# A change to a kernel

A Trainium2 kernel in raw Bass. Each change is traced through the code before it is run; then its result is given, and at the end why.

## The inputs

From the reference program:

~~~python
D_MODEL = 1024
BATCH = 1
SEQ = 512
DEPTH = 1
DEC_BATCH = 8
DEC_SEQ = 4
PAST_LEN = 256
PAGE_SIZE = 128
MIX_WIDTH = D_MODEL
ATTN_WIDTH = MIX_WIDTH // 2
SSM_WIDTH = MIX_WIDTH - ATTN_WIDTH
DIFF_HEAD_DIM = 64
N_DIFF_HEADS = ATTN_WIDTH // (2 * DIFF_HEAD_DIM)
SSM_GROUP = 16
N_SSM_GROUPS = SSM_WIDTH // SSM_GROUP
SSM_STATE = 64
N_MEM = 256
N_MEM_HEADS = 4
MEM_HEAD_DIM = D_MODEL // N_MEM_HEADS
D_FF = -(-8 * D_MODEL // (3 * 256)) * 256
IN_COLS = 3 * ATTN_WIDTH + SSM_WIDTH
Q_BLOCK = 128
RMS_EPS = 1e-6
DT_MIN = 1e-3
DT_MAX = 1e-1
kernel_name = "hybrid_diffattn_s5_memory_decoder_step"
~~~

The reference program's inputs, by name, type and shape:

~~~text
x_prompt: float32 [1, 512, 1024]
x_sample: float32 [8, 4, 1024]
mem_prompt: float32 [1, 256, 1024]
cache_k: float32 [1, 20, 128, 4, 128]
cache_v: float32 [1, 20, 128, 4, 128]
page_table: int32 [8, 2]
state_ssm_re: float32 [1, 8, 32, 64]
state_ssm_im: float32 [1, 8, 32, 64]
cache_mem_k: float32 [1, 8, 256, 4, 256]
cache_mem_v: float32 [1, 8, 256, 4, 256]
g_mix_pre: float32 [1, 1024]
g_mix_post: float32 [1, 1024]
w_in: float32 [1, 1024, 2048]
lam_q1: float32 [1, 64]
lam_k1: float32 [1, 64]
lam_q2: float32 [1, 64]
lam_k2: float32 [1, 64]
g_subln: float32 [1, 128]
ssm_lam_re: float32 [1, 32, 64]
ssm_lam_im: float32 [1, 32, 64]
ssm_log_dt: float32 [1, 32]
ssm_b_re: float32 [1, 32, 64, 16]
ssm_b_im: float32 [1, 32, 64, 16]
ssm_c_re: float32 [1, 32, 16, 64]
ssm_c_im: float32 [1, 32, 16, 64]
ssm_d: float32 [1, 32, 16]
w_glu: float32 [1, 512, 512]
g_ssm_out: float32 [1, 512]
w_out: float32 [1, 1024, 1024]
g_mem_pre: float32 [1, 1024]
g_mem_post: float32 [1, 1024]
g_mem_kv: float32 [1, 1024]
w_mq: float32 [1, 1024, 1024]
w_mk: float32 [1, 1024, 1024]
w_mv: float32 [1, 1024, 1024]
w_mo: float32 [1, 1024, 1024]
g_ffn_pre: float32 [1, 1024]
g_ffn_post: float32 [1, 1024]
w_gate: float32 [1, 1024, 2816]
w_up: float32 [1, 1024, 2816]
w_down: float32 [1, 2816, 1024]
~~~

## The kernel

This version passes the check below. Parts that the changes do not touch are left out, as marked.

~~~python
import math
import numpy as np
import concourse.bass as bass
from concourse import mybir
from concourse.alu_op_type import AluOpType as ALU
from contextlib import ExitStack
F32 = mybir.dt.float32
F32R = mybir.dt.float32r
I32 = mybir.dt.int32
ACT = mybir.ActivationFunctionType
AX_X = mybir.AxisListType.X
P = 128
D = 1024
KT = D // P
NP_TOK = 512
DB, DT = 8, 4
NS_TOK = DB * DT
TOK = NP_TOK + NS_TOK
HALF = TOK // 2
PAGES, PAGE = 2, 128
PAST = PAGES * PAGE
NH, HD = 4, 64
NMEM, MH, MD = 256, 4, 256
NG, GH, SP_ = 32, 16, 64
CT_N = NG * SP_ // P
SF = NG * GH // P
CH = 4
NBLK = NP_TOK // CH
NB = TOK // CH
DFF = 2816
FT = DFF // P
EPS = 1e-6
LAM_INIT = 0.8 - 0.6 * math.exp(-0.3 * 0)
# ... lines 34 to 39 stand in the diff
N_LAM_LOADS = 4 + 1
SLOPES = [2.0 ** (-8.0 * (h + 1) / NH) for h in range(NH)]
G_MIX_PRE, G_MIX_POST, G_MEM_PRE, G_MEM_POST, G_MEM_KV, G_FFN_PRE, G_FFN_POST = range(0, 56, 8)
G_SSM, SSM_D, G_SUB, LAM_RE, LAM_IM, N_PAR = 56, 60, 64, 65, 81, 97
ALIBI_W = NP_TOK
DEC_W = PAST + NS_TOK
RING = 8
GROUP = 4
def shape_tables():
    ident = np.eye(P, dtype=np.float32)
    ones = np.ones((P, P), np.float32)
    p = np.arange(P)[:, None]
    x = np.arange(ALIBI_W)[None, :]
    dist = (p + (NP_TOK - P) - x).astype(np.float32)
    alibi = np.stack([np.where(dist >= 0, -s * dist, NEG) for s in SLOPES], 1).astype(np.float32)
    dec = np.full((P, 2, DEC_W), NEG, np.float32)
    sel = np.zeros((P, 2), np.float32)
    for r in range(P):
        h, q = (r % 16) // 4, r % 4
        sel[r, (r % 32) // 16] = 1.0
        for t in range(2):
            b = 4 * t + r // 32
            dec[r, t, :PAST] = -SLOPES[h] * (PAST + q - np.arange(PAST)).astype(np.float32)
            for j in range(q + 1):
                dec[r, t, PAST + b * DT + j] = -SLOPES[h] * float(q - j)
    return {"t_ident": ident, "t_ones": ones, "t_alibi": alibi, "t_dec": dec, "t_sel": sel}
def build(nc, A, O):
    ctx = ExitStack()
    sems = {}
    def sem(name):
        if name not in sems:
            sems[name] = ctx.enter_context(nc.semaphore(name))
        return sems[name]
    S = sem
    base = [16512]
    def at(name, shape, dtype, off):
        return nc.alloc_sbuf_tensor_at(name, shape, dtype, offset=off)
# ... lines 77 to 90 left out
    TMP = take(4 * TOKB)
# ... lines 92 to 99 left out
    small = at("small", [P, 64], F32, take(256))
# ... lines 101 to 117 left out
    h_root = at("h_root", [P, 5 * NH], F32, TMP + 512)
# ... lines 119 to 207 left out
    def bank(i):
        return pall[:, i, :]
# ... lines 210 to 253 left out
    def sevens(n):
        return sum(not classic(x) for x in range(n))
    def hi_made(n, i):
        return sum(len(pieces(x)) for x in range(n)) + list(pieces(n)).index(i) + 1
# ... lines 258 to 270 left out
    def group_end(d):
        return 1 + max(n for n, (what, at_, _) in enumerate(sev) if what == "down" and at_[0] == d)
# ... lines 273 to 294 left out
    def g_batch(p, i):
        return sum(len(batches(x)) for x in range(p)) + i + 1
# ... lines 297 to 307 left out
    def sev_tiles(n):
        what, at_, _ = sev[n]
        if what == "down":
            return z_down[:, 2 * at_[1], :], z_down[:, 2 * at_[1] + 1, :]
        if what == "up":
            return sq[:, 0, :], sq[:, 1, :]
        return gate_tile(at_, 0), gate_tile(at_, 1)
    def input_made(t):
        return x_sum_f[:, 2, 0] if t == 1 else x_sum_f[:, t, 1]
    def gate_tile(p, m):
        return gate_odd[m][:] if p % 2 else tt[:, m, :]
    H0, H1 = slice(0, HALF), slice(HALF, TOK)
    J_W_IN = 0
    J_GLU = J_W_IN + 16
    J_OUT = J_GLU + 4
    J_MK = J_OUT + 8
    J_MV = J_MK + 8
    J_MQ = J_MV + 8
    J_MO = J_MQ + 8
    J_FFN = J_MO + 16
    assert J_FFN % 2 == 0
    def used(n):
        if n <= U_OUT - 1:
            return J_W_IN + 2 * (n + 1) if n < U_GLU else J_OUT
        if n < U_MO:
            return J_OUT + 2 * (n - U_OUT + 1)
        return J_MO + (6, 8, 14, 16)[n - U_MO]
    NORMS = [("ssmn", SF), ("n1", KT), ("n2", KT), ("n3", 2 * KT), ("n4", 2 * KT), ("n5", KT)]
    SPLIT, RESID, HALVED = ("ssmn", "n2", "n4"), ("n1", "n3"), ("n3", "n4")
    def counted(name, what, n):
        before = NORMS[:[x for x, _ in NORMS].index(name)]
        if name == "n3" and what in ("sq", "add"):
            return S("n3_" + what), n
        if what in ("sq", "add"):
            n += sum(t - (what == "add") * (2 if x in HALVED else 1) for x, t in before if x != "n3")
        elif what in ("hi", "lo"):
            n += sum(t for x, t in before if x in SPLIT)
# ... lines 345 to 351 stand in the diff
        return slice(a * HALF, (a + 1) * HALF)
    def half_adds(i):
        return sum(1 for k, _ in HALF_ORDER[:i + 1] if k)
    def n3_add_after(i):
        return counted("n3", "add", half_adds(i if HALF_ORDER[i][0] else i + 1))
    CHUNK = HALF // 4
    def columns(name, a):
        c = 8 * (name == "n4") + 4 * a
        return small[0:CHUNK, c:c + 4]
    def n4_add_after(a, k):
        return counted("n4", "add", 7 * a + max(1, k))
    READS_RSTD = {"n2": counted("n1", "y", KT), "n1": (S("subln_t"), NH)}
    ATT = [(h, i) for h in range(NH) for i in range(4)]
    MATT = [(h, i) for h in range(MH) for i in range(4)]
    SQ_ACT, SQ_DVE = (0, 1, 4), (2, 3)
    XS_ACT, XS_DVE = (0, 4), (1, 2, 3)
    X_BANKS = (4, 6) * (KT // 2)
    order = [("par", 0), ("main", 0), ("mats_c", 0), ("main", 1), ("main", 2), ("mats_b", 0), ("mats_b", 1), ("main", 3),
             ("fir", 0), ("main", 4), ("s5s", 0), ("main", 5), ("s5s", 1), ("main", 6), ("s5y", 0), ("s5s", 2), ("m7", 0),
             ("s5y", 1), ("s5s", 3), ("m7", 1), ("vtr", 0), ("ktr", 0), ("vtr", 1), ("ktr", 1), ("s5y", 2)]
    for t in range(2, 5):
        order += [("vtr", t), ("ktr", t)]
    order += [("y1", f) for f in range(SF - 1)]
    order += [("s5y", 3), ("y1", SF - 1), ("s5_end", 0), ("att", 0), ("exp", 0), ("glu", 0), ("glu", 1), ("att", 1), ("exp", 1), ("atd", 0), ("glu", 2)]
    between = {2: [("glu", 3), ("dkt", 0), ("dkt", 1)], 3: [("dkt", 2), ("dkt", 3), ("ssm_sum", 0)],
               4: [("ssm_root", 0), ("dkt", 4), ("dkt", 5), ("ssm_rows", 0), ("dkt", 6), ("dkt", 7)],
               5: [("ssm_t", 0), ("ssm_t", 1), ("dks", 0), ("dkt", 8), ("ssm_t", 2), ("ssm_t", 3), ("dkt", 9)],
               6: [("ssm_l", 0), ("dsm", 0), ("dkt", 10), ("dkt", 11)], 7: [("dsc", 0), ("dpt", 0), ("dkt", 12), ("dkt", 13)],
               8: [("dpe", 0), ("dv", 0), ("dkt", 14), ("dkt", 15)], 9: [("do", 0), ("dot", 0), ("dks", 1), ("hsum", 0), ("first_out", 0)],
               10: [("dsm", 1)], 11: [("dsc", 1), ("dpt", 1), ("hsum", 1)], 12: [("dpe", 1), ("dv", 1), ("out_hi", 0)],
               13: [("do", 1)], 14: [("dot", 1)], 15: [("hsum", 2)], 16: [("out_s5", 0)]}
    for n in range(2, len(ATT) + 2):
        if n < len(ATT):
            order.append(("att", n))
        if n % 4 == 2 and n > 4:
            order.append(("attv", n // 4 - 1))
        order += between.get(n, [])
# ... lines 389 to 424 left out
    act_own, dve_own = S("act_own"), S("dve_own")
# ... lines 426 to 428 left out
    def _(sp_eng):
# ... lines 430 to 475 left out
        for kind, n in order:
# ... lines 477 to 524 left out
            elif kind == "ssm_root":
# ... lines 526 to 565 left out
        for n, (what, at_, np_) in enumerate(sev):
# ... lines 567 to 569 left out
            if what == "down":
                k0 = 2 * GROUP * at_[0]
                src = down[:, k0:k0 + 2 * np_, at_[1] * 256:(at_[1] + 1) * 256]
            else:
                src = (gate if what == "gate" else up)[:, :, at_ * 256:(at_ + 1) * 256]
# ... lines 575 to 593 left out
    def _(pool):
# ... lines 595 to 617 left out
        for k in range(1, SF):
            e.wait_ge(*counted("ssmn", "sq", k + 1))
            if k == 1:
                e.tensor_tensor(sqacc[:], sq[:, 0, :], sq[:, 1, :], ALU.add).then_inc(S("norm_add"), 1)
            else:
                e.wait_ge(*counted("ssmn", "add", k - 1))
# ... lines 624 to 662 left out
    def _(act):
        e = act
        own = [0]
        def done(ins):
            own[0] += 1
            ins.then_inc(act_own, 1)
            e.wait_ge(act_own, own[0])
# ... lines 670 to 678 left out
        def hi_ahead(n):
            while todo[0] <= min(n, U_FFN - 1):
                _, kts, cols = units[todo[0]]
                split_hi(todo[0], kts, cols)
                todo[0] += 1
        def square_glu(k):
            e.wait_ge(S("y2"), k + 1)
            if k >= 2:
                e.wait_ge(*counted("ssmn", "add", k - 1))
            e.activation(sq[:, k % 2, :], uT[:, k, :], ACT.Square, scale=0.5 * (SF * P) ** -0.5).then_inc(S("norm_sq"), 1)
        def gained(name, before, gbase, between=lambda k: None):
            for k in range(KT):
                if k:
                    between(k)
                e.wait_ge(*counted(before, "y", k + 1))
# ... lines 694 to 703 left out
        def root(name):
            e.wait_ge(*counted(name, "sum", 1))
            if name in READS_RSTD:
                e.wait_ge(*READS_RSTD[name])
            e.activation(two(rstd[:]), halves(6), ACT.Sqrt, bias=small[:, EPS_COL:EPS_COL + 1]).then_inc(S("norm_root"), 1)
# ... lines 709 to 739 left out
        e.activation(small[:, 60:61], small[:, EPS_COL:EPS_COL + 1], ACT.Sqrt)
# ... lines 741 to 745 left out
        e.activation(small[:, 8:12], small[:, 8:12], ACT.Sqrt)
        e.activation(small[0:NS_TOK, 12:13], small[0:NS_TOK, 12:13], ACT.Sqrt).then_inc(S("x_root"), 1)
# ... lines 748 to 783 left out
        for kind, n in order:
# ... lines 785 to 848 left out
            elif kind == "exp":
# ... lines 850 to 852 left out
                for c in range(2):
                    ins = e.activation(a_s[:, n % 2, c, 0:nk], a_s[:, n % 2, c, 0:nk], ACT.Exp,
                                       bias=small[:, 28 + 2 * (n % 2) + c:29 + 2 * (n % 2) + c],
# ... lines 856 to 862 left out
                e.activation(fin[:, 1, :], bank(2)[:, 256:512], ACT.Copy).then_inc(S("fin_ready"), 1)
            elif kind == "y1":
                e.wait_ge(S("yssm"), n + 1)
                e.wait_ge(S("s5_h"), 2 * SF)
                e.activation(y1_hi[:, n, :], uT[:, n, :], ACT.Copy).then_inc(S("y1_hi"), 1)
            elif kind == "dkt":
                b, g = n // 2, n % 2
                e.wait_ge(S("dkT_full"), n + 1)
                if n == 8:
                    e.wait_ge(S("ds_done"), 1)
                e.activation(d_kT[b % 4][:, 2 * g:2 * g + 2, :], bank(6 + g).rearrange("p (a b) -> p a b", a=2), ACT.Copy)\
                    .then_inc(S("dkT_done"), 1)
            elif kind == "dsm":
                e.wait_ge(S("ds_max"), n + 1)
                e.activation(d_p[:, n, :], d_p[:, n, :], ACT.Exp, bias=small[:, D_NM + n:D_NM + n + 1],
                             accum_out=small[:, D_L + n:D_L + n + 1]).then_inc(S("ds_exp"), 1)
            elif kind == "do":
                e.wait_ge(S("dv_done"), n + 1)
                e.activation(d_o[:, n, :], bank(4), ACT.Copy).then_inc(S("do_out"), 1)
            elif kind == "subln":
                e.wait_ge(S("subln_sum"), NH + 1)
                e.activation(h_root[:, 0:16], bank(7)[:, 320:336], ACT.Sqrt, bias=small[:, EPS_COL:EPS_COL + 1]).then_inc(S("subln_root"), 1)
                e.activation(h_root[0:NS_TOK, 16:20], bank(7)[0:NS_TOK, 336:340], ACT.Sqrt, bias=small[0:NS_TOK, EPS_COL:EPS_COL + 1])\
                    .then_inc(S("subln_root"), 1)
                for h in range(NH):
                    e.wait_ge(S("subln_t"), h + 1)
                    e.activation(att_hi[:, h, :], tt[:, h % 2, :], ACT.Copy, scale=small[:, 27:28]).then_inc(S("subln_hi"), 1)
            elif kind == "hsumd":
                e.activation(small[:, 60:61], small[:, EPS_COL:EPS_COL + 1], ACT.Sqrt)
                e.wait_ge(S("dT_out"), 2)
                e.activation(sq_dec[:], oT[:, :, NP_TOK:TOK], ACT.Square, scale=P ** -0.5).then_inc(S("subln_sq"), 1)
            elif kind == "glu":
                m = n
                if m >= 2:
                    e.wait_ge(S("y2"), m - 1)
                e.wait_ge(acc_full, J_GLU + m + 1)
                e.activation(two(tt[:, m % 2, :]), acc(J_GLU + m), ACT.Tanh, scale=0.5).then_inc(acc_out, 1)
                if m:
# ... lines 901 to 910 stand in the diff
            elif kind == "out_hi":
                hi_ahead(U_OUT + 1)
            elif kind == "mem_a":
                e.wait_ge(mem_in, 16)
                for t in range(2):
                    e.activation(mem_sq[:, t, :], mem_nat[:, t, :], ACT.Square, accum_out=small[:, t:t + 1]).then_inc(S("x_ss"), 1)
                e.wait_ge(S("x_eps_ms"), 3 + 1)
                e.activation(small[:, 8:10], small[:, 8:10], ACT.Sqrt).then_inc(S("x_root"), 1)
                e.wait_ge(S("x_rstd"), 2 + 1)
                for t in range(2):
                    e.activation(mem_nat[:, t, :], mem_nat[:, t, :], ACT.Copy, scale=small[:, 16 + t:17 + t]).then_inc(S("ms_ready"), 1)
            elif kind == "mem_t":
                k = n
                e.wait_ge(S("mT_full"), k + 1)
                e.activation(mn_hi[:, k, :], bank(6 + k % 2)[:, 0:NMEM], ACT.Copy,
                             scale=par[:, G_MEM_KV + k:G_MEM_KV + k + 1]).then_inc(S("mn_hi"), 1)
            elif kind == "out":
                k = n
                if k in (2, 4, 6):
                    hi_ahead(U_OUT + k // 2 + 1)
                evac_squared("n1", J_OUT + k + 1, J_OUT + k, k, z[:, k, :], G_MIX_POST)
        hi_ahead(U_MK + 1)
        root("n1")
        def memory_tokens(pr, t):
            e.wait_ge(acc_full, J_MK + 4 * pr + 2 + t + 1)
            e.activation((mk_tok if pr < 2 else mv_tok)[:, t, (pr % 2) * 512:(pr % 2 + 1) * 512], bank(2 * (pr % 2) + t), ACT.Copy)\
                .then_inc(acc_out, 1 if t else 3)
        def keys_turned(g):
            e.wait_ge(S("mkt_full"), g + 1)
            e.activation(mkT[:, 4 * (g // 2):4 * (g // 2) + 4, (g % 2) * P:(g % 2 + 1) * P],
                         bank(6 + g % 2).rearrange("p (c n) -> p c n", c=4), ACT.Copy).then_inc(S("mkt_ready"), 1)
        def memory_unit(u):
            if u % 2:
                memory_tokens(u // 2, 0)
            hi_ahead(U_MK + u + 2)
            if u % 2:
                memory_tokens(u // 2, 1)
# ... lines 948 to 956 left out
        root("n2")
        for n_ in range(3):
            hi_ahead(U_MQ + n_ + 1)
        for kind, n in mem_order:
            if kind == "ma":
# ... lines 962 to 964 left out
                e.activation(m_p[:, n % 4, :], bank(4 + n % 2)[:, 0:NMEM], ACT.Exp, scale=MD ** -0.5,
                             bias=small[:, 28 + n % 4:29 + n % 4], accum_out=small[:, 32 + n % 4:33 + n % 4]).then_inc(S("att_exp"), 1)
# ... lines 967 to 975 left out
            elif kind == "dsm":
                e.wait_ge(S("ds_max"), 2 + 1)
                for t in range(2):
                    e.activation(dm_p[:, t, :], bank(3)[:, t * NMEM:(t + 1) * NMEM], ACT.Exp, scale=MD ** -0.5,
                                 bias=small[:, D_NM + t:D_NM + t + 1], accum_out=small[:, D_L + t:D_L + t + 1]).then_inc(S("ds_exp"), 1)
# ... lines 981 to 995 left out
        def root_half(name, src, a):
            e.wait_ge(*counted(name, "sum", a + 1))
            e.activation(columns(name, a), src[0:CHUNK, 300:304], ACT.Sqrt, bias=small[0:CHUNK, EPS_COL:EPS_COL + 1]).then_inc(S("norm_root"), 1)
# ... lines 999 to 1011 left out
        for i in range(13):
# ... lines 1013 to 1019 left out
            elif i == 11:
                e.activation(small[:, 60:61], small[:, EPS_COL:EPS_COL + 1], ACT.Sqrt)
# ... lines 1022 to 1066 left out
        def sev_copy(n, i):
            what, at_, _ = sev[n]
            if what == "down" and at_[0] or classic(n):
                return
            if i == 0:
                if what == "gate" and at_ > 1:
                    e.wait_ge(S("g_made"), 3 * (at_ - 1))
                elif what == "up":
                    e.wait_ge(S("g_made"), 3 * (at_ - 1) + 2)
                elif what == "down" and at_[1] == 0:
# ... lines 1077 to 1132 left out
        for n, (what, at_, np_) in enumerate(sev):
            if n < 2:
                continue
            before, p = sev[n - 1][:2]
# ... lines 1137 to 1149 left out
            if before == "gate":
                silu(p, 0)
                silu(p, 1)
            elif before == "up" and n > 2:
                g_hi(p, 1 if plain(p) else 0)
            sev_copy(n, 1)
            sev_copy(n, 2)
            if n == 2:
                g_hi(p, 0)
            if before == "up" and plain(p):
                g_hi(p, 2)
            for i in range(1, 6):
                sev_hi(n + 1, i)
            if what == "up" and plain(at_):
                g_hi(at_, 0)
            sev_hi(n + 1, 6)
            w_copy(n + 2)
        e.wait_ge(*counted("n5", "sum", 1))
        e.activation(small[:, Y_RSTD:Y_RSTD + 4], bank(4)[:, 0:4], ACT.Sqrt).then_inc(S("norm_root"), 1)
        e.activation(small[0:NS_TOK, Y_RSTD + 4:Y_RSTD + 5], bank(4)[0:NS_TOK, 4:5], ACT.Sqrt).then_inc(S("norm_root"), 1)
    @block.vector
    def _(dve):
        e = dve
        own = [0]
        def done(ins):
            own[0] += 1
            ins.then_inc(dve_own, 1)
            e.wait_ge(dve_own, own[0])
        def mul(out, a, b):
            return e.tensor_tensor(out, a, b, ALU.mult)
        def add(out, a, b):
            return e.tensor_tensor(out, a, b, ALU.add)
        def sub(out, a, b):
            return e.tensor_tensor(out, a, b, ALU.subtract)
        def add_square(name, k):
            e.wait_ge(*counted(name, "sq", k + 1))
            if k == 1:
                add(sqacc[:], sq[:, 0, :], sq[:, 1, :]).then_inc(S("norm_add"), 1)
            else:
                e.wait_ge(*counted(name, "add", k - 1))
                add(sqacc[:], sqacc[:], sq[:, k % 2, :]).then_inc(S("norm_add"), 1)
# ... lines 1191 to 1196 stand in the diff
        def low_part(name, gbase, k):
            e.wait_ge(*counted(name, "hi", k + 1))
            e.scalar_tensor_tensor(out=x_lo[:, k, :], in0=yT[:, k, :], scalar=par[:, gbase + k:gbase + k + 1],
                                   in1=x_hi[:, k, :].bitcast(F32), op0=ALU.mult, op1=ALU.subtract).then_inc(S("norm_lo"), 1)
        lo_done = [0]
        def split_lo():
            n = lo_done[0]
            _, kts, cols = units[n]
            e.wait_ge(w_hi_ready, n + 1)
            w = kts * cols
            sub(w_lo[:, n % 2, 0:w], w_raw[:, n % 2, 0:w], w_hi[:, n % 2, 0:w].bitcast(F32)).then_inc(w_lo_ready, 1)
            lo_done[0] += 1
        e.memset(small[:, EPS_COL:EPS_COL + 1], EPS).then_inc(S("x_eps_ms"), 1)
        for t in SQ_DVE:
            e.wait_ge(S(f"x_in{t}"), 16)
            e.tensor_tensor_reduce(out=xs[:, t, :], in0=x_nat[:, t, :], in1=x_nat[:, t, :], scale=1.0, scalar=0.0, op0=ALU.mult, op1=ALU.add,
                                   accum_out=small[:, t:t + 1]).then_inc(S("x_ss"), 1)
        e.wait_ge(rows_in, 16 * N_ROW_LOADS)
        e.tensor_copy(dt_rows[:], dt2[:].unsqueeze(2).broadcast_to([CT_N, 2, SP_])).then_inc(S("dt_rows"), 1)
        e.wait_ge(S("x_ss"), 5)
        e.tensor_scalar(small[:, 8:12], small[:, 0:4], 1.0 / D, EPS, ALU.mult, ALU.add).then_inc(S("x_eps_ms"), 1)
        e.tensor_scalar(small[0:NS_TOK, 12:13], small[0:NS_TOK, 4:5], 1.0 / D, EPS, ALU.mult, ALU.add).then_inc(S("x_eps_ms"), 1)
        e.wait_ge(S("x_root"), 1)
        e.reciprocal(small[:, 16:20], small[:, 8:12]).then_inc(S("x_rstd"), 1)
        e.reciprocal(small[0:NS_TOK, 20:21], small[0:NS_TOK, 12:13]).then_inc(S("x_rstd"), 1)
        e.wait_ge(S("x_rstd"), 2)
        e.wait_ge(S("x_ss"), 5)
        for t in XS_DVE:
            e.tensor_scalar(xs[:, t, :], x_nat[:, t, :], small[:, 16 + t:17 + t], None, ALU.mult).then_inc(S("xs_ready"), 1)
        e.wait_ge(S("par_full"), 1)
        done(e.tensor_copy(par[:], bank(0)[:, 0:N_PAR]))
        e.tensor_scalar(par[:, G_SSM:G_SSM + SF], par[:, G_SSM:G_SSM + SF], 0.5, None, ALU.mult).then_inc(S("par_ready"), 1)
        e.wait_ge(S("par_full"), 2)
        e.tensor_copy(sp[:, 0], bank(2)[:, 0:CT_N]).then_inc(S("dtT_ready"), 1)
        e.wait_ge(S("lam_in"), 16 * N_LAM_LOADS)
        for i in range(2):
            e.tensor_tensor_reduce(out=lamp[:, i, :], in0=lamv[:, 2 * i, :], in1=lamv[:, 2 * i + 1, :], scale=1.0,
                                   scalar=0.0, op0=ALU.mult, op1=ALU.add, accum_out=small[:, 24 + i:25 + i])\
# ... lines 1235 to 1239 left out
        def p_args():
# ... lines 1241 to 1243 left out
            e.tensor_scalar(small[:, 27:28], par[:, G_SUB:G_SUB + 1], 1.0 - LAM_INIT, None, ALU.mult)
            done(e.scalar_tensor_tensor(out=small[:, 44:45], in0=sel[:, 1:2], scalar=small[:, 26:27], in1=sel[:, 0:1],
                                        op0=ALU.mult, op1=ALU.add))
# ... lines 1247 to 1249 left out
            done(e.tensor_scalar(c(8), c(7), 1.0 / (2 * math.pi), None, ALU.mult))
# ... lines 1251 to 1253 left out
            c2 = float(np.float32(math.floor((2 * math.pi - c1) * 2 ** 21) / 2 ** 21))
            c3 = 2 * math.pi - c1 - c2
            for part in (c1, c2, c3):
                done(e.scalar_tensor_tensor(out=c(7), in0=c(8), scalar=-part, in1=c(7), op0=ALU.mult, op1=ALU.add))
# ... lines 1258 to 1266 left out
        for k in range(KT):
# ... lines 1268 to 1272 left out
            e.scalar_tensor_tensor(out=x_lo[:, k, :], in0=banks(X_BANKS[k]), scalar=par[:, G_MIX_PRE + k:G_MIX_PRE + k + 1],
                                   in1=x_hi[:, k, :].bitcast(F32), op0=ALU.mult, op1=ALU.subtract).then_inc(S("xs_lo"), 1)
# ... lines 1275 to 1279 left out
        def att_tail(n):
# ... lines 1281 to 1284 left out
            done(e.reciprocal(small[:, R + o:R + o + 2], small[:, L + o:L + o + 2]))
            done(mul(small[:, R + o + 1:R + o + 2], small[:, R + o + 1:R + o + 2], small[:, 26:27]))
            done(e.tensor_scalar(a_s[:, n % 2, 1, 0:nk], a_s[:, n % 2, 1, 0:nk], small[:, R + o + 1:R + o + 2], None, ALU.mult))
            if n >= 2:
                e.wait_ge(S("att_pT"), n - 1)
            e.scalar_tensor_tensor(out=a_p[:, n % 2, 0:nk], in0=a_s[:, n % 2, 0, 0:nk], scalar=small[:, R + o:R + o + 1],
                                   in1=a_s[:, n % 2, 1, 0:nk], op0=ALU.mult, op1=ALU.add).then_inc(S("att_p"), 1)
        def ssm_low(k):
            e.wait_ge(*counted("ssmn", "hi", k + 1))
            e.scalar_tensor_tensor(out=ssm_lo[:, k, :], in0=uT[:, k, :], scalar=par[:, G_SSM + k:G_SSM + k + 1],
                                   in1=ssm_hi[:, k, :].bitcast(F32), op0=ALU.mult, op1=ALU.subtract).then_inc(S("norm_lo"), 1)
        for kind, n in order:
            if kind == "par":
                e.wait_ge(par_in, 16 * N_PAR_LOADS)
                e.wait_ge(S("p_funcs"), 2 + 3)
                done(e.tensor_scalar(c(9), c(4), -1.0, 1.0, ALU.mult, ALU.add))
                done(e.reciprocal(c(9), c(9)))
# ... lines 1302 to 1305 left out
                done(e.tensor_scalar(c(12), c(12), -2.0, None, ALU.mult))
# ... lines 1307 to 1309 left out
                done(e.scalar_tensor_tensor(out=c(14), in0=c(11), scalar=2.0, in1=c(13), op0=ALU.mult, op1=ALU.mult))
# ... lines 1311 to 1314 left out
                done(e.reciprocal(c(15), c(15)))
# ... lines 1316 to 1329 left out
                done(e.scalar_tensor_tensor(out=pw[:, 1, 2], in0=lr, scalar=2.0, in1=li, op0=ALU.mult, op1=ALU.mult))
# ... lines 1331 to 1337 left out
                for _ in range(2):
# ... lines 1339 to 1342 left out
                    done(e.tensor_scalar(c(5), c(12), 2.0, None, ALU.mult))
# ... lines 1344 to 1404 left out
            elif kind == "fir":
                split_lo()
                e.wait_ge(S("fir_out"), 1 + 4)
                for f in range(SF):
                    e.scalar_tensor_tensor(out=fir[:, f, 0, :], in0=ident[:], scalar=par[:, SSM_D + f:SSM_D + f + 1],
                                           in1=fir[:, f, 0, :], op0=ALU.mult, op1=ALU.add).then_inc(S("fir_ready"), 1)
# ... lines 1411 to 1420 left out
            elif kind == "s5s":
# ... lines 1422 to 1439 left out
                for r in range(2):
                    for q in range(4):
                        ct = 4 * f + q
                        ins = e.tensor_tensor_scan(W03[:, r, q * NBLK:(q + 1) * NBLK], r4[:, ct:ct + 1].broadcast_to([P, NBLK]),
                                                   sc[:, r, q * NBLK:(q + 1) * NBLK], 0.0, ALU.mult, ALU.add)
# ... lines 1445 to 1458 left out
            elif kind == "att":
# ... lines 1460 to 1472 left out
                e.tensor_scalar(small[:, NM + o:NM + o + 2], small[:, MX + o:MX + o + 2], -1.0, None, ALU.mult).then_inc(S("att_max"), 1)
# ... lines 1474 to 1479 left out
            elif kind == "dsm":
# ... lines 1481 to 1484 left out
                e.tensor_scalar(small[:, D_NM + t:D_NM + t + 1], small[:, D_MX + t:D_MX + t + 1], -1.0, None, ALU.mult)\
                    .then_inc(S("ds_max"), 1)
            elif kind == "dsc":
                t = n
                e.wait_ge(S("ds_exp"), t + 1)
                done(e.reciprocal(small[:, D_R + t:D_R + t + 1], small[:, D_L + t:D_L + t + 1]))
                done(mul(small[:, D_R + t:D_R + t + 1], small[:, D_R + t:D_R + t + 1], small[:, 44:45]))
                e.tensor_scalar(d_p[:, t, :], d_p[:, t, :], small[:, D_R + t:D_R + t + 1], None, ALU.mult).then_inc(S("dp"), 1)
            elif kind == "dpe":
                t = n
                e.wait_ge(S("dpT_full"), t + 1)
                past = bank(4)[:, 0:PAST].rearrange("p (g b c r) -> p g b c r", g=PAGES, b=4, c=2)
                new = bank(4)[0:NS_TOK, PAST:PAST + P].rearrange("p (b c r) -> p b c r", b=4, c=2)
                dst, dstn = d_pT[:, :, 4 * t:4 * t + 4, 0:16], d_pTn[:, 4 * t:4 * t + 4, 0:16]
                e.tensor_copy(dst, past[:, :, :, 0, :])
                done(e.tensor_copy(dstn, new[:, :, 0, :]))
                add(dst, dst, past[:, :, :, 1, :])
                add(dstn, dstn, new[:, :, 1, :]).then_inc(S("dpT"), 1)
            elif kind == "dot":
                t = n
                e.wait_ge(S("doT_full"), t + 1)
                for h in range(NH):
                    src = bank(4)[:, h * P:(h + 1) * P].rearrange("p (b r) -> p b r", b=4)[:, :, 4 * h:4 * h + 4]
                    ins = e.tensor_copy(oT[:, h, NP_TOK + 16 * t:NP_TOK + 16 * t + 16].rearrange("p (b q) -> p b q", b=4), src)
                ins.then_inc(S("dT_out"), 1)
            elif kind == "subln":
                def low(h):
                    e.wait_ge(S("subln_hi"), h + 1)
                    e.scalar_tensor_tensor(out=att_lo[:, h, :], in0=tt[:, h % 2, :], scalar=small[:, 27:28],
                                           in1=att_hi[:, h, :].bitcast(F32), op0=ALU.mult, op1=ALU.subtract).then_inc(S("subln_lo"), 1)
                e.wait_ge(S("subln_root"), 2)
                e.reciprocal(h_root[:, 0:16], h_root[:, 0:16]).then_inc(S("subln_r"), 1)
                e.reciprocal(h_root[0:NS_TOK, 16:20], h_root[0:NS_TOK, 16:20]).then_inc(S("subln_r"), 1)
                for h in range(NH):
                    e.wait_ge(S("subln_rb"), h + 1)
                    if h >= 2:
                        e.wait_ge(S("subln_lo"), h - 1)
                    mul(tt[:, h % 2, :], oT[:, h, :], banks(4 + 2 * (h % 2))).then_inc(S("subln_t"), 1)
                    if h:
                        low(h - 1)
                low(NH - 1)
                lo_done[0] += 2
                e.wait_ge(w_lo_ready, U_OUT + 2)
            elif kind == "glu":
                m = n
                e.wait_ge(acc_out, J_GLU + m + 1)
# ... lines 1531 to 1538 stand in the diff
                if n:
                    ssm_low(n - 1)
            elif kind == "ssm_l":
                ssm_low(SF - 1)
            elif kind == "mem_a":
                e.wait_ge(S("x_ss"), 5 + 2)
                e.tensor_scalar(small[:, 8:10], small[:, 0:2], 1.0 / D, EPS, ALU.mult, ALU.add).then_inc(S("x_eps_ms"), 1)
                e.wait_ge(S("x_root"), 1 + 1)
                e.reciprocal(small[:, 16:18], small[:, 8:10]).then_inc(S("x_rstd"), 1)
            elif kind == "mem_t":
                k = n
                e.wait_ge(S("mn_hi"), k + 1)
                e.scalar_tensor_tensor(out=mn_lo[:, k, :], in0=bank(6 + k % 2)[:, 0:NMEM], scalar=par[:, G_MEM_KV + k:G_MEM_KV + k + 1],
                                       in1=mn_hi[:, k, :].bitcast(F32), op0=ALU.mult, op1=ALU.subtract).then_inc(S("mn_lo"), 1)
            elif kind == "xT":
                k = n
                e.wait_ge(S("xT_full"), k + 1)
                e.tensor_copy(yT[:, k, :], banks(4)).then_inc(S("xT_out"), 1)
            elif kind == "out":
                k = n
                if k in (2, 4, KT - 2):
                    split_lo()
                if k:
                    add_square("n1", k)
        split_lo()
        make_rstd("n1")
        e.wait_ge(S("xT_out"), KT)
        for k in range(KT + 1):
            if 1 <= k < KT - 1:
                split_lo()
            if k < KT:
                mul(tt[:, k % 2, :], z[:, k, :], rstd[:]).then_inc(S("norm_r"), 1)
                e.wait_ge(*counted("n1", "r", k + 1))
                add(yT[:, k, :], yT[:, k, :], tt[:, k % 2, :]).then_inc(S("norm_y"), 1)
            if k:
                low_part("n2", G_MEM_PRE, k - 1)
        split_lo()
        make_rstd("n2")
# ... lines 1577 to 1583 left out
        def ma_tail(n):
            o = n % 4
            e.wait_ge(S("att_exp"), len(ATT) + n + 1)
            done(e.reciprocal(small[:, R + o:R + o + 1], small[:, L + o:L + o + 1]))
            e.tensor_scalar(m_p[:, o, :], m_p[:, o, :], small[:, R + o:R + o + 1], None, ALU.mult).then_inc(S("att_p"), 1)
# ... lines 1589 to 1596 left out
        for kind, n in mem_order:
            if kind == "ma":
# ... lines 1599 to 1601 left out
                e.tensor_scalar(small[:, NM + o:NM + o + 1], small[:, MX + o:MX + o + 1], -MD ** -0.5, None, ALU.mult).then_inc(S("att_max"), 1)
# ... lines 1603 to 1608 left out
            elif kind == "dsm":
                e.wait_ge(S("dms"), 16)
                done(e.reduce_max(small[:, D_MX:D_MX + 2], bank(3).rearrange("p (t n) -> p t n", t=2), AX_X))
                e.tensor_scalar(small[:, D_NM:D_NM + 2], small[:, D_MX:D_MX + 2], -MD ** -0.5, None, ALU.mult).then_inc(S("ds_max"), 1)
            elif kind == "dsc":
                e.wait_ge(S("ds_exp"), 2 + 2)
                done(e.reciprocal(small[:, D_R:D_R + 2], small[:, D_L:D_L + 2]))
                for t in range(2):
                    e.tensor_scalar(dm_p[:, t, :], dm_p[:, t, :], small[:, D_R + t:D_R + t + 1], None, ALU.mult).then_inc(S("dp"), 1)
# ... lines 1618 to 1644 left out
        def recip_half(name, a):
            e.wait_ge(*counted(name, "root", a + 1))
            e.reciprocal(columns(name, a), columns(name, a)).then_inc(S("norm_recip"), 1)
# ... lines 1648 to 1655 left out
        def low_half(a, k):
            n = 8 * a + k
            e.wait_ge(*counted("n4", "hi", n + 1))
            e.scalar_tensor_tensor(out=x_lo[:, k, in_half(a)], in0=yT[:, k, in_half(a)], scalar=par[:, G_FFN_PRE + k:G_FFN_PRE + k + 1],
                                   in1=x_hi[:, k, in_half(a)].bitcast(F32), op0=ALU.mult, op1=ALU.subtract).then_inc(S("norm_lo"), 1)
# ... lines 1661 to 1734 left out
        def input_sum(t):
# ... lines 1736 to 1738 left out
            if t == 0:
                for j in range(4):
                    ins = e.tensor_scalar(t1[:, j, :], t1[:, j, :], gain(2 * j), None, ALU.mult)
            else:
                e.wait_ge(S("x_sum"), min(t, 2))
                for j in range(4):
                    k, a = ((1, 1), (0, 0), (1, 0))[t - 1]
                    ins = e.scalar_tensor_tensor(out=(t2, t3, x_sum4[:])[t - 1][:, j, :], in0=y[:, j, k, a, :], scalar=gain(2 * j + k),
                                                 in1=(t1, t2, t2)[t - 1][:, j, :], op0=ALU.mult, op1=ALU.subtract)
# ... lines 1748 to 1783 left out
        def sev_evac(n):
            what, at_, _ = sev[n]
# ... lines 1786 to 1790 left out
            if what == "up":
# ... lines 1792 to 1797 left out
            in_bank = what != "down"
# ... lines 1799 to 1803 left out
            if what == "up":
# ... lines 1805 to 1808 left out
            elif what == "gate":
# ... lines 1810 to 1814 left out
            if what == "gate":
# ... lines 1816 to 1820 left out
            elif what == "up":
# ... lines 1822 to 1906 left out
        for n, (what, at_, np_) in enumerate(sev):
# ... lines 1908 to 1911 left out
            adds = what == "down" and at_[0] > 0
# ... lines 1913 to 1925 left out
        done(e.reciprocal(sqacc_y[:], sqacc_y[:]))
        done(e.tensor_scalar(sqacc_y[:], sqacc_y[:], EPS / P, None, ALU.mult))
# ... lines 1928 to 1939 left out
        e.tensor_scalar(zg[:, 1, :], z_down[:, KT - 1, :], par[:, G_FFN_POST + KT - 1:G_FFN_POST + KT], None, ALU.mult).then_inc(S("zg"), 1)
        zg_out(KT - 1)
        e.wait_ge(*counted("n5", "root", 2))
        e.reciprocal(small[:, Y_RSTD:Y_RSTD + 4], small[:, Y_RSTD:Y_RSTD + 4])
        done(e.reciprocal(small[0:NS_TOK, Y_RSTD + 4:Y_RSTD + 5], small[0:NS_TOK, Y_RSTD + 4:Y_RSTD + 5]))
        e.wait_ge(S("zgT_out"), 2 * KT)
        for t in range(5):
            rows = P if t < 4 else NS_TOK
            e.wait_ge(S("yT_full"), t + 1)
            e.scalar_tensor_tensor(out=y_tok[0:rows, t, :], in0=y_tok[0:rows, t, :], scalar=small[0:rows, Y_RSTD + t:Y_RSTD + t + 1],
                                   in1=y_banks(t)[0:rows, :], op0=ALU.mult, op1=ALU.add).then_inc(S("y_ready"), 1)
    @block.tensor
    def _(pe):
# ... lines 1953 to 1958 left out
        def product(j, w_slot, cols, col, x_h, x_l, k_x, kts, first=True, last=True, k_off=0, ready=None):
            if first and j >= 2:
                e.wait_ge(acc_out, j - 1)
            for k in range(kts):
                if ready:
                    e.wait_ge(*ready(k))
# ... lines 1965 to 1980 left out
        def unit(n, j, kts, cols, x_h, x_l, k_x=0, first=True, last=True, ready=None):
            e.wait_ge(w_lo_ready, n + 1)
            for m in range(cols // P):
                product(j + m, n % 2, cols, m * P, x_h, x_l, k_x, kts, first, last, ready=None if m else ready).then_inc(acc_full, 1)
        def keep_busy(out, n):
            for _ in range(n):
# ... lines 1987 to 2088 left out
        for kind, n in order:
# ... lines 2090 to 2146 left out
                w = P if n < 4 else NS_TOK
                heads_to_tokens(bank(3), kT, n, w).then_inc(S("ktr_full"), 1)
            elif kind == "att":
                h, i = ATT[n]
                nk = (i + 1) * P
                if n >= 1:
                    e.wait_ge(S("att_biased"), n)
                else:
                    e.wait_ge(S("v_tok_ready"), 5)
                for c in range(2):
                    rows = slice(64 * c, 64 * c + 64)
                    ins = mm(bank(c)[:, 0:nk], qT[rows, h, i * P:(i + 1) * P], kT[rows, h, 0:nk], start=True, stop=True)
                ins.then_inc(S("att_s"), 1)
            elif kind == "attp":
                att_tail(n)
            elif kind == "attv":
                e.wait_ge(S("att_pTo"), 4 * n + 4)
                e.wait_ge(*((S("att_oT"), n) if n else (S("norm_t"), SF)))
                for k in range(4):
                    ins = mm(bank(5)[:, k * P:512], v_tok[:, k, n * P:(n + 1) * P], a_pT[:, k, k * P:512], start=k == 0, stop=k == 3)
                ins.then_inc(S("att_pv"), 1)
            elif kind == "s5_end":
                e.wait_ge(S("s5_in"), 2 * SF)
                e.wait_ge(S("s5_h"), 2 * SF)
                transposes(bank(2)[:, 0:P], [carry[:, :, 0]])
                transposes(bank(2)[:, P:2 * P], [carry[:, :, 1]])
                transposes(bank(2)[:, 2 * P:], [st_end[r][:] for r in range(2)]).then_inc(S("fin_full"), 1)
            elif kind == "dkt":
                b, g = n // 2, n % 2
                e.wait_ge(S(f"dk_in{b % 2}"), 32 * (b // 2 + 1))
                if n == 0:
                    e.wait_ge(acc_out, J_GLU + SF)
                elif n >= 2:
                    e.wait_ge(S("dkT_done"), n - 1)
                transposes(bank(6 + g), [d_k[:, b % 2, pg, (2 * g + h) * P:(2 * g + h + 1) * P] for h in range(2) for pg in range(PAGES)])\
                    .then_inc(S("dkT_full"), 1)
            elif kind == "dks":
# ... lines 2184 to 2190 stand in the diff
                    for b in range(4):
                        mm(bank(3)[32 * b:32 * b + 32, 0:PAST], d_qz[:, h, 4 * n + b, :], d_kT[b][:, h, :], start=h == 0, stop=h == NH - 1)
                for h in range(NH):
                    ins = mm(bank(3)[:, PAST:DEC_W], d_qz[:, h, 4 * n:4 * n + 4, :].rearrange("p b r -> p (b r)"), kT[:, h, NP_TOK:TOK],
                             start=h == 0, stop=h == NH - 1)
                ins.then_inc(S("ds_done"), 1)
            elif kind == "dpt":
                t = n
                if t:
                    e.wait_ge(S("dT_out"), 1)
                keep_busy(bank(4), 8)
                e.wait_ge(S("dp"), t + 1)
                transposes(bank(4), [d_p[:, t, 0:P], d_p[:, t, P:2 * P], d_p[:, t, PAST:DEC_W]]).then_inc(S("dpT_full"), 1)
            elif kind == "dv":
                e.wait_ge(S("ds_max"), n + 1)
                keep_busy(bank(3), 5)
                e.wait_ge(S("dpT"), n + 1)
                e.wait_ge(S("dv_in"), 16 * PAGES * DV_N * (n + 1))
                if n:
                    e.wait_ge(S("do_out"), 1)
                mm(bank(4), d_pTn[:, 4 * n:4 * n + 4, :].rearrange("p b r -> p (b r)"), v_new[:], start=True, stop=False)
                for pg in range(PAGES):
                    for b in range(4):
                        ins = mm(bank(4)[32 * b:32 * b + 32, :], d_pT[:, pg, 4 * n + b, :], d_v[:, b, pg, :], start=False, stop=pg == PAGES - 1)
                ins.then_inc(S("dv_done"), 1)
            elif kind == "dot":
                t = n
                keep_busy(bank(3), 4)
                e.wait_ge(S("do_out"), t + 1)
                transposes(bank(4), [d_o[:, t, h * P:(h + 1) * P] for h in range(NH)]).then_inc(S("doT_full"), 1)
            elif kind == "subln":
                out_s5(1, 0, 2)
                head_sums(3)
                e.wait_ge(S("subln_sq"), 1)
                for h in range(NH):
                    ins = mm(bank(7)[0:NS_TOK, 336 + h:337 + h], sq_dec[:, h, :], ones[:, 0:1], start=True, stop=True)
                ins.then_inc(S("subln_sum"), 1)
                out_s5(1, 2, 2)
                e.wait_ge(S("subln_r"), 2)
                for h in range(NH):
# ... lines 2231 to 2233 left out
                    for c in range(4):
                        mm(bank(b)[:, c * P:(c + 1) * P], h_root[:, 4 * h + c:4 * h + c + 1].broadcast_to([P, P]), ident[:], start=True, stop=True)
                    mm(bank(b + 1)[:, 0:NS_TOK], h_root[0:NS_TOK, 16 + h:17 + h].broadcast_to([NS_TOK, P]), ident[0:NS_TOK, 0:NS_TOK],
# ... lines 2237 to 2239 left out
            elif kind == "out_s5":
                e.wait_ge(w_lo_ready, U_OUT + 1)
                e.wait_ge(*counted("ssmn", "lo", SF))
                e.wait_ge(S("att_biased"), len(ATT))
                out_s5(0, 0, 4)
            elif kind == "glu":
# ... lines 2246 to 2249 left out
                product(J_GLU + n, U_GLU % 2, 512, n * P, y1_hi, y1_lo, 0, SF,
                        ready=(lambda k: (S("y1_lo"), k + 1)) if n == 0 else None).then_inc(acc_full, 1)
            elif kind == "ssm_sum":
                e.wait_ge(S("k_tok_ready"), 5)
                e.wait_ge(*counted("ssmn", "add", SF - 1))
                for c in range(8):
                    ins = mm(bank(3)[0:CHUNK, 320 + c:321 + c], sqacc[:, c * CHUNK:(c + 1) * CHUNK], ones[:, 0:1], start=True, stop=True)
                ins.then_inc(S("norm_sum"), 1)
            elif kind == "ssm_rows":
                e.wait_ge(S("norm_recip"), 1)
                for c in range(8):
                    ins = mm(halves(4)[:, c // 4, c % 4 * CHUNK:(c % 4 + 1) * CHUNK], small[0:CHUNK, 8 + c:9 + c].broadcast_to([CHUNK, P]),
                             ident[0:CHUNK, 0:CHUNK], start=True, stop=True)
# ... lines 2263 to 2269 left out
            elif kind == "out":
# ... lines 2271 to 2274 left out
                product(j, u % 2, 256, m * P, att_hi, att_lo, 0, 4, False, True,
                        ready=(lambda k: (S("subln_lo"), k + 1)) if n == 0 else None).then_inc(acc_full, 1)
# ... lines 2277 to 2292 left out
        for u in range(8):
            mk_unit(u)
            if u in (2, 4):
                pr = u // 2 - 1
                if pr == 0:
                    e.wait_ge(*counted("n1", "root", 1))
# ... lines 2299 to 2341 left out
        for kind, n in mem_order:
# ... lines 2343 to 2389 left out
        def sum_half(out, name, a):
            e.wait_ge(*counted(name, "add", 7 * (a + 1)) if name == "n4" else counted("n3", "add", 14 if a else half_adds(11)))
            for c in range(4):
                lo = a * HALF + c * CHUNK
                ins = mm(out[0:CHUNK, 300 + c:301 + c], sqacc[:, lo:lo + CHUNK], ones[:, 0:1], start=True, stop=True)
            ins.then_inc(S("norm_sum"), 1)
        def rows_half(out, name, a):
            e.wait_ge(S("norm_recip"), 1 + 2 * (name == "n4") + a + 1)
            for c in range(4):
                ins = mm(out[:, c * CHUNK:(c + 1) * CHUNK], columns(name, a)[:, c:c + 1].broadcast_to([CHUNK, P]), ident[0:CHUNK, 0:CHUNK],
# ... lines 2400 to 2456 left out
        def sev_input(n, i, j):
            what, at_, _ = sev[n]
            if what == "down":
# ... lines 2460 to 2470 left out
        def seven(n):
            what, at_, np_ = sev[n]
# ... lines 2473 to 2575 left out
def kernel(**inputs):
# ... lines 2577 to 2587 left out
    return tuple(r.results[0][f"out_{name}"] for name, _ in _OUTS)
~~~

## The check

Each version is built for the chip and then run in the instruction-level simulator with its race detector on. The run must end, and the outputs must be finite and agree with the reference within bounds. A version can fail by a data race, a semaphore race, a deadlock, NaN or inf, wrong values, a read of memory that it has not written, or a refusal by the build. The simulator fills memory that was never written with NaN and refuses most reads of bytes that still belong to an earlier tile.

## Change 1, to the kernel above

~~~diff
--- before.py
+++ after.py
@@ -34,6 +34,7 @@
 NEG = -1e30
 Y_RSTD = 0
 EPS_COL = 51
+ROOT_GUESS = float(0x5F3759DF)
 D_NM, D_L, D_R, D_MX = 52, 54, 56, 58
 N_ROW_LOADS = 13
 N_PAR_LOADS = 2 + 4 + 2
@@ -345,7 +346,7 @@
         elif what in ("y", "r"):
             n += sum(t for x, t in before if x in RESID)
         else:
-            n += sum(2 if x in HALVED else 1 for x, _ in before)
+            n += sum(2 if x in HALVED else 1 for x, _ in before if what != "root" or x != "ssmn")
         return S("norm_" + what), n
     HALF_ORDER = [(4 * g + m, a) for g in range(2) for a in range(2) for m in range(4)]
     def in_half(a):
@@ -901,10 +902,6 @@
                     square_glu(m - 1)
                 if m == SF - 1:
                     square_glu(m)
-            elif kind == "ssm_root":
-                e.wait_ge(*counted("ssmn", "sum", 1))
-                e.activation(small[0:CHUNK, 8:16], bank(3)[0:CHUNK, 320:328], ACT.Sqrt, bias=small[0:CHUNK, EPS_COL:EPS_COL + 1])\
-                    .then_inc(S("norm_root"), 1)
             elif kind == "ssm_t":
                 e.wait_ge(S("norm_t"), n + 1)
                 e.activation(ssm_hi[:, n, :], uT[:, n, :], ACT.Copy, scale=par[:, G_SSM + n:G_SSM + n + 1]).then_inc(S("norm_hi"), 1)
@@ -1191,6 +1188,16 @@
         def sum_squares(name, tiles):
             for k in range(1, tiles):
                 add_square(name, k)
+        def inverse_root(y, ms, x, t, ready):
+            done(e.tensor_scalar(x, ms, EPS, None, ALU.add))
+            done(e.tensor_scalar(y.bitcast(I32), x.bitcast(I32), -0.5, ROOT_GUESS, ALU.mult, ALU.add))
+            for i in range(4):
+                done(mul(t, x, y))
+                done(e.scalar_tensor_tensor(out=t, in0=t, scalar=-0.5, in1=y, op0=ALU.mult, op1=ALU.mult))
+                ins = e.scalar_tensor_tensor(out=y, in0=t, scalar=1.5, in1=y, op0=ALU.add, op1=ALU.mult)
+                if i < 3:
+                    done(ins)
+            ins.then_inc(ready, 1)
         def make_rstd(name):
             e.wait_ge(*counted(name, "root", 1))
             done(e.reciprocal(rstd[:], rstd[:]))
@@ -1531,8 +1538,8 @@
                 e.scalar_tensor_tensor(out=uT[:, m, :], in0=tt[:, m % 2, :], scalar=1.0, in1=uT[:, m, :], op0=ALU.add, op1=ALU.mult)\
                     .then_inc(S("y2"), 1)
             elif kind == "ssm_root":
-                e.wait_ge(*counted("ssmn", "root", 1))
-                e.reciprocal(small[0:CHUNK, 8:16], small[0:CHUNK, 8:16]).then_inc(S("norm_recip"), 1)
+                e.wait_ge(*counted("ssmn", "sum", 1))
+                inverse_root(small[0:CHUNK, 8:16], bank(3)[0:CHUNK, 320:328], small[0:CHUNK, 0:8], small[0:CHUNK, 16:24], S("norm_recip"))
             elif kind == "ssm_t":
                 e.wait_ge(S("norm_rows"), 1)
                 mul(two(uT[:, n, :]), two(uT[:, n, :]), halves(4)).then_inc(S("norm_t"), 1)
@@ -2184,7 +2191,7 @@
                 e.wait_ge(S("dkT_done"), 8 * (n + 1))
                 if n == 0:
                     e.wait_ge(S("dqz"), 8)
-                    e.wait_ge(*counted("ssmn", "root", 1))
+                    e.wait_ge(S("norm_recip"), 1)
                 else:
                     e.wait_ge(S("ds_max"), 1)
                 for h in range(NH):
~~~

### Trace

1. Hunks in order.
   - Hunk 1: new constant `ROOT_GUESS`, 0x5F3759DF as a float.
   - Hunk 2: `counted` omits `ssmn` from the predecessors when `what == "root"`. It touches `norm_root` targets only.
   - Hunk 3: ACT loses the `ssm_root` Sqrt, its wait on `norm_sum`, its read of bank 3 and its `norm_root` increment.
   - Hunk 4: new DVE helper `inverse_root`.
   - Hunk 5: DVE `ssm_root` waits for `norm_sum`, then calls the helper with y = `small[0:CHUNK, 8:16]`, ms = bank 3 columns 320:328, x = `small[.., 0:8]`, t = `small[.., 16:24]`, ready = `norm_recip`.
   - Hunk 6: PE `dks` 0 waits for `norm_recip` 1 instead of the ssmn root.

2. Do the `norm_root` counts still match? NORMS is ssmn, n1, n2, n3, n4, n5, with n3 and n4 halved.
   - Increments now: n1 one, n2 one, n3 two, n4 two, n5 two (the two closing ACT Sqrts), total 8.
   - Targets: n1 gives 0+1 = 1. n2 gives 1+1 = 2. n3 gives 2+1 and 2+2. n4 gives 4+1 and 4+2. n5's `counted("n5", "root", 2)` gives 1+1+2+2+2 = 8.
   - The printed waits in `make_rstd`, `recip_half` and PE before the memory pairs all go through `counted`, so they shift together. Whether an omitted line waits on `norm_root` with a raw number cannot be told.

3. Do `norm_sum` and `norm_recip` keep their counts?
   - The filter `what != "root" or x != "ssmn"` is true for every x when what is "sum", so sum targets stand. `counted("ssmn", "sum", 1)` is `norm_sum` 1, incremented by the last of the eight PE column sums.
   - `norm_recip` got one increment from the old reciprocal. It now gets one from `ins.then_inc(ready, 1)` after the loop. `rows_half` waits for `1 + 2 * (name == "n4") + a + 1`, whose leading 1 is that increment. Closed.

4. Arithmetic. HALF = 272 and CHUNK = 68, so each operand is [68, 8].
   - x = ms + 1e-6.
   - The next op reads x's bits as int32, multiplies by -0.5, adds 1597463007 and writes an int32 view of y. The Trainium skill says integer operands are converted to fp32, exact only below 2^24, and immediates are fp32.
   - For x near 1 the bits are 1065353216. The result is about 1597463007 - 532676608 = 1064786399, rounded to a multiple of 64 or 128. That is about 1e-5 relative in the mantissa, against a seed error of about 3.4e-2. Whether the conversion rounds or truncates is therefore irrelevant.
   - Loop: t = x*y; t = (t * -0.5) * y = -0.5xy²; y = (t + 1.5) * y. This is the Newton step for 1/sqrt(x).
   - Errors fall roughly 3.4e-2, 1.7e-3, 5e-6, then fp32 rounding. The fourth pass is spare.
   - The old path gave 1/sqrt(ms + EPS), with the same EPS as `EPS_COL`. No extra scale is lost: the removed Sqrt had no scale argument.

5. Hazards inside the helper. The Trainium skill warns that a DVE read-after-write needs a semaphore even on one engine.
   - x: `done(...)` waits before the bit operation reads it. y seed: `done`. t after `mul`: `done`. t after the scaled product: `done`.
   - y for i = 0, 1, 2: `done(ins)`. At i = 3 y is not waited on locally; it carries `norm_recip`, the semaphore PE waits for.
   - In-place use (`out=t, in0=t`, and y both in1 and out) has identical element positions, so each element is read before it is written.
   - `dve_own` grows by 2 + 4*2 + 3 = 13 through `own[0]`. Printed waits on it use the running count, so no fixed target goes stale.

6. Operand legality.
   - One PSUM input only, in the first `tensor_scalar`, whose output is in SBUF. All others are SBUF at partition 0, so two-input ops start in the same quadrant.
   - Both bitcasts are 4-byte to 4-byte on sliced access patterns. `I32` is defined at the top.
   - `scalar_tensor_tensor` with an immediate scalar already occurs in the kernel. An arithmetic `tensor_scalar` on int32 with float immediates is covered by the conversion rule.

7. Bank 3. Can PE overwrite or collide while DVE reads it?
   - PE's `ssm_sum` signals `norm_sum` on its last matmul; matmuls complete in order. DVE reads once, in the first `done` operation.
   - PE's `ssm_rows`, later in `between[4]`, waits for `norm_recip` 1 before writing `halves(4)`. `dks` 0 in `between[5]` waits for it again before writing bank 3. `norm_recip` comes after the DVE read completes.
   - Between the two, PE's printed work is `dkt` 4 and 5 (banks 6 and 7) and `att` (banks 0 and 1). The body of PE's `att_tail` is left out, and its bank is unseen. The reader's window opens at the same `norm_sum` as before.

8. Scratch columns 0:8: who else holds them?
   - Early: `x_ss` sums in 0:5, read by DVE's two `tensor_scalar` into 8:13 before `x_root`. Long finished; later `done` waits cover them.
   - Later: ACT `mem_a` writes `small[:, t:t + 1]` waiting only for `mem_in`. Could it run during the Newton loop? It is in no printed part of `order` up to the attention loop, so it seems to sit in the omitted tail.
   - If after `between[5]`, ACT has passed `ssm_t`, `e.wait_ge(S("norm_t"), n + 1)`. `norm_t` follows DVE's wait for `norm_rows`, hence PE's wait for `norm_recip`. That chain orders it.
   - n3's `columns` at 0:8 and Y_RSTD come much later.

9. Scratch columns 16:24.
   - Early: x reciprocals in 16:21, read by ACT for tiles 0 and 4 and by DVE for 1, 2, 3. Those feed PE and then DVE's `xs_lo` work, before any attention.
   - `mem_a` rewrites 16:18 on DVE after `norm_rows`.
   - Neighbours are lambda at 24:27, gain 27, NM 28:32, L from 32, and 44. All are at or above 24. The assignments of R and MX are left out; no printed line places them in 16:24.

10. Columns 8:16. PE `ssm_rows` reads `small[0:CHUNK, 8 + c:9 + c]` after `norm_recip`. The next DVE write, `mem_a`'s 8:10, follows `norm_rows`. Closed.

11. Waits lost with the ACT block. ACT no longer waits for `norm_sum` 1, which implied the ssmn adds had finished with `sq`. By name, ACT next writes `sq` in `evac_squared` for n1, after `ssm_t`. Its `norm_t` wait implies `norm_recip`, thus DVE's `norm_sum` wait. DVE's own rewrite of `sqacc` is behind that same direct wait.

12. Deadlock? PE emits the sums in `between[3]`; DVE needs only those in `between[4]`; PE then needs `norm_recip`. The removed ACT hop shortens the chain and no new edge points backwards.

13. No fault is found. The riskiest access is the borrowed `small[.., 0:8]` against ACT's `mem_a` accumulator, closed by ACT's `norm_t` wait. Next are the int32 seed (closed by step 4) and the unseen column and bank assignments. The forecast is a pass.

Verdict before the run: it passes the check (chance of passing: 87 in 100).

### Result

The version passed the check.

## Why change 1 passed

A near version failed with a data race:

~~~text
RaceCondition: Single-core race (core 0)
WRITE(h_root_77) without proper synchronization with prior op WRITE(d_kT2_119) which is Activation instruction #124, but this WRITE is only synchronized with Activation instructions through #118.
Prior Instruction I-1383 : ACT Activation wait:S[dkT_full]>=5 out=[dt.float32@d_kT2_119_set:[[1024, 128], [1, 512]]] in=[dt.float32@pall_set+3072:[[4096, 128], [1, 512]], 0, 1, 0] func=ActivationFunctionType.Copy  update:S[dkT_done]++1
[cut]
~~~

From that version to this one:

~~~diff
--- before.py
+++ after.py
@@ -1540,5 +1540,5 @@
             elif kind == "ssm_root":
                 e.wait_ge(*counted("ssmn", "sum", 1))
-                inverse_root(small[0:CHUNK, 8:16], bank(3)[0:CHUNK, 320:328], h_root[0:CHUNK, 0:8], h_root[0:CHUNK, 8:16], S("norm_recip"))
+                inverse_root(small[0:CHUNK, 8:16], bank(3)[0:CHUNK, 320:328], small[0:CHUNK, 0:8], small[0:CHUNK, 16:24], S("norm_recip"))
             elif kind == "ssm_t":
                 e.wait_ge(S("norm_rows"), 1)
~~~

The weakest place is the scratch for the Newton loop. Removing ACT's `ssm_root` block frees ACT from `norm_sum`. After `("ssm_root", 0)` in `between[4]`, ACT can go straight to `("dkt", 4)` while DVE is still in `inverse_root`. That copy writes `d_kT[b % 4]`, with b = 4 // 2 = 2.

The near version put x and t in `h_root[0:CHUNK, 0:8]` and `h_root[0:CHUNK, 8:16]`. `h_root` lies at `TMP + 512`. The message pairs WRITE(h_root_77) with WRITE(d_kT2_119), the ACT copy waiting for `dkT_full` >= 5, which is `dkt` 4. It says that the write is synchronized with Activation only through #118, while the copy is #124. So the two tensors share bytes and nothing orders the writes.

The deciding rule comes from the message: overlapping writes on two engines need a synchronization. The passing call uses `small[0:CHUNK, 0:8]` and `small[0:CHUNK, 16:24]`. `small` has its own `take(256)`, which `dkt` does not write, and the printed ACT writes near this point use columns from 28 up. The later `mem_a` users of 0:2 and 16:18 likely come behind `norm_t` and `norm_rows`, though their place in `order` is not printed. Inside the helper, `done(...)` waits for each result before the next instruction reads it.

The trace in hindsight. The forecast was right. Steps 8 and 9 decided it, by asking who else holds the borrowed columns; step 5 closed the same-engine reads. The recount agrees: `norm_root` targets 1, 2, 3 and 4, 5 and 6, and 8; 13 increments of `dve_own`; seed 1064786399. Step 8 placed `mem_a` in the unprinted tail of `order`, step 9 left R and MX open, and step 7 left PE's `att_tail` bank open. The run reports no race or wrong value from any of these. It also settles, for the simulator, that the int32 seed is accepted and accurate enough; the chip was not run.

To carry over. When work moves from one engine to another and borrows scratch, check the scratch's bytes, aliases included, against what the freed engine can now write before the next semaphore joins the two.
